# A change to a kernel

A Trainium2 kernel in Tile. Each change is traced through the code before it is run; then its result is given, and at the end why.

## The inputs

From the reference program:

~~~python
D_MODEL = 1024
BATCH = 1
SEQ = 512
DEPTH = 2
HEAD_DIM = 64
BLOCK = 128
LRU_WIDTH = D_MODEL // 2
LRU_BLOCKS = 8
LRU_BLOCK = LRU_WIDTH // LRU_BLOCKS
CONV_WIDTH = 4
LRU_C = 8.0
FOX_HEADS = (D_MODEL // 2) // HEAD_DIM
DIL_HEADS = (D_MODEL // 2) // HEAD_DIM
DIL_PATTERN = ((128, 1), (512, 4), (2048, 16))
SWA_Q_HEADS = (D_MODEL // 2) // HEAD_DIM
SWA_KV_HEADS = 2
SWA_WINDOW = 128
MEM_LEN = 256
XA_HEADS = 4
XA_HEAD_DIM = D_MODEL // XA_HEADS
D_FF = 4 * D_MODEL
ROPE_THETA = 10000.0
EPS = 1e-6
N_EVEN = (DEPTH + 1) // 2
N_ODD = DEPTH // 2
FOX_W = FOX_HEADS * HEAD_DIM
DIL_W = DIL_HEADS * HEAD_DIM
SWA_QW = SWA_Q_HEADS * HEAD_DIM
SWA_KW = SWA_KV_HEADS * HEAD_DIM
AB_IN = 2 * LRU_WIDTH + 3 * FOX_W + FOX_HEADS
AB_MIX = LRU_WIDTH + FOX_W
CD_IN = 3 * DIL_W + SWA_QW + 2 * SWA_KW
CD_MIX = DIL_W + SWA_QW
kernel_name = "hybrid_rglru_fox_dilated_swa_trunk"
_drawn_inputs = setup_inputs
def setup_inputs(seed: int = 0) -> dict:
    key = jax.random.key(seed)
    ks = iter(jax.random.split(key, 40))
    f32 = jnp.float32
    def nrm(shape, scale):
        return scale * jax.random.normal(next(ks), shape, f32)
    def gain(shape):
        return 1.0 + 0.05 * jax.random.normal(next(ks), shape, f32)
    a8 = jax.random.uniform(next(ks), (N_EVEN, LRU_WIDTH), f32, 0.9, 0.999)
    a0 = a8 ** (1.0 / LRU_C)
    lru_lambda = jnp.log(a0) - jnp.log1p(-a0)
    return {
        "x": nrm((BATCH, SEQ, D_MODEL), 1.0),
        "mem": nrm((BATCH, MEM_LEN, D_MODEL), 1.0),
        "ab_norm": gain((N_EVEN, D_MODEL)),
        "ab_w_in": nrm((N_EVEN, D_MODEL, AB_IN), D_MODEL ** -0.5),
        "ab_conv_w": nrm((N_EVEN, CONV_WIDTH, LRU_WIDTH), CONV_WIDTH ** -0.5),
        "ab_conv_b": nrm((N_EVEN, LRU_WIDTH), 0.05),
        "lru_w_a": nrm((N_EVEN, LRU_BLOCKS, LRU_BLOCK, LRU_BLOCK), LRU_BLOCK ** -0.5),
        "lru_b_a": nrm((N_EVEN, LRU_WIDTH), 0.05),
        "lru_w_i": nrm((N_EVEN, LRU_BLOCKS, LRU_BLOCK, LRU_BLOCK), LRU_BLOCK ** -0.5),
        "lru_b_i": nrm((N_EVEN, LRU_WIDTH), 0.05),
        "lru_lambda": lru_lambda,
        "fox_b_f": jax.random.uniform(next(ks), (N_EVEN, FOX_HEADS), f32, 1.0, 4.0),
        "ab_w_out": nrm((N_EVEN, AB_MIX, D_MODEL), AB_MIX ** -0.5),
        "cd_norm": gain((N_ODD, D_MODEL)),
        "cd_w_in": nrm((N_ODD, D_MODEL, CD_IN), D_MODEL ** -0.5),
        "cd_sink": nrm((N_ODD, SWA_Q_HEADS), 0.5),
        "cd_w_out": nrm((N_ODD, CD_MIX, D_MODEL), CD_MIX ** -0.5),
        "xa_norm": gain((DEPTH, D_MODEL)),
        "xa_mem_norm": gain((DEPTH, D_MODEL)),
        "xa_w_q": nrm((DEPTH, D_MODEL, D_MODEL), D_MODEL ** -0.5),
        "xa_w_kv": nrm((DEPTH, D_MODEL, 2 * D_MODEL), D_MODEL ** -0.5),
        "xa_w_o": nrm((DEPTH, D_MODEL, D_MODEL), D_MODEL ** -0.5),
        "mlp_norm": gain((DEPTH, D_MODEL)),
        "mlp_w_up": nrm((DEPTH, D_MODEL, D_FF), D_MODEL ** -0.5),
        "mlp_w_down": nrm((DEPTH, D_FF, D_MODEL), D_FF ** -0.5),
        "final_norm": gain((D_MODEL,)),
    }
def setup_inputs(seed=0):
    import zlib
    import numpy as np
    out = dict(_drawn_inputs(seed))
    spreads = {}
    factors = {'lru_b_a': 8.0,
     'lru_b_i': 8.0,
     'cd_norm': 4.137,
     'cd_sink': 37.099,
     'xa_norm': 8.0,
     'xa_mem_norm': 5.948}
    for name, (base, spread) in spreads.items():
        noise = np.random.default_rng([zlib.crc32(name.encode()), seed]).standard_normal(out[name].shape)
        drawn = base * np.exp(spread * noise) if base else spread * noise
        out[name] = __import__('jax').numpy.asarray(drawn.astype(out[name].dtype))
    for name, factor in factors.items():
        out[name] = (out[name] * factor).astype(out[name].dtype)
    return out
~~~

## The kernel

This version passes the check below. Parts that the changes do not touch are left out, as marked.

~~~python
import math
from contextlib import ExitStack
import numpy as np
import concourse.bass as bass
import concourse.tile as tile
from concourse import mybir
F32 = mybir.dt.float32
F32R = mybir.dt.float32r
BF16 = mybir.dt.bfloat16
AF = mybir.ActivationFunctionType
ALU = mybir.AluOpType
AX = mybir.AxisListType
PSUM = bass.MemoryType.PSUM
S = 512
D = 1024
MEM = 256
EPS = 1e-6
NEG = -1e30
_COLS = {}
_N = 0
for _name, _w in [
    ("ab_norm", 8), ("cd_norm", 8), ("xa_norm", 16), ("xa_mem_norm", 16), ("mlp_norm", 16),
# ... lines 23 to 27 left out
NPAR = _N
def build(ctx, tc, a):
    nc = tc.nc
    V, A, G, T, SY = nc.vector, nc.scalar, nc.gpsimd, nc.tensor, nc.sync
    cst = ctx.enter_context(tc.tile_pool(name="cst", bufs=1))
    big = ctx.enter_context(tc.tile_pool(name="big", bufs=1))
    wp = ctx.enter_context(tc.tile_pool(name="wp", bufs=3))
    wk = ctx.enter_context(tc.tile_pool(name="wk", bufs=1))
    sm = ctx.enter_context(tc.tile_pool(name="sm", bufs=4))
    psm = ctx.enter_context(tc.tile_pool(name="psm", bufs=4, space=PSUM))
    pss = ctx.enter_context(tc.tile_pool(name="pss", bufs=2, space=PSUM))
    pst = ctx.enter_context(tc.tile_pool(name="pst", bufs=1, space=PSUM))
    BUFS = {"hgh": 8, "hgl": 8, "acth": 8, "actl": 8, "qkh": 4, "qkl": 4, "vh": 4, "vl": 4,
            "kv": 8, "pth": 4, "ptl": 4}
    cnt = [0]
    def t2k(tag, dt=F32, shape=None):
        cnt[0] += 1
        return wk.tile(shape or [128, 512], dt, tag=tag, name=f"{tag}_{cnt[0]}", bufs=BUFS[tag])
    def pmm():
        cnt[0] += 1
        return psm.tile([128, 512], F32, tag="mm", name=f"mm_{cnt[0]}", bufs=3)
    def psc():
        cnt[0] += 1
        return pss.tile([128, 512], F32, tag="s", name=f"s_{cnt[0]}", bufs=2)
    def ptr():
        cnt[0] += 1
        return pst.tile([128, 512], F32, tag="t", name=f"t_{cnt[0]}", bufs=2)
    def ppv():
        cnt[0] += 1
        return pst.tile([128, 512], F32, tag="pv", name=f"pv_{cnt[0]}", bufs=1)
    def small(w, tag="sm", bufs=6, dt=F32):
        cnt[0] += 1
        return sm.tile([128, w], dt, tag=f"{tag}{w}", name=f"{tag}_{cnt[0]}", bufs=bufs)
    par = cst.tile([128, NPAR], F32, name="par")
    SY.dma_start(out=par, in_=a["par"])
    def col(name, i):
        c = _COLS[name] + i
        return par[:, c:c + 1]
    hT = big.tile([128, 8, S], F32, name="hT")
    started = []
    first = wp.tile([128, 1024], F32, tag="wr", name="wr_first", bufs=2)
# ... lines 69 to 73 left out
    ident = cst.tile([128, 128], F32, name="ident")
    SY.dma_start(out=ident, in_=a["ident"])
    ones = cst.tile([128, 2], F32R, name="ones")
# ... lines 77 to 79 left out
    ready, now = {}, [0.0]
    def step(c, f, need=(), give=()):
        return (c, f, need, give)
    def emit(s):
        c, f, need, give = s
        now[0] = max([now[0], *(ready[x] for x in need)])
        f()
        now[0] += c
        for x, late in give:
            ready[x] = now[0] + late
    def run(steps):
        for s in steps:
            emit(s)
    def merge(*lists):
        tot = [max(sum(s[0] for s in x), 1e-9) for x in lists]
        at = [0] * len(lists)
        done = [0.0] * len(lists)
        while True:
            left = [i for i in range(len(lists)) if at[i] < len(lists[i])]
            if not left:
                return
            when = {i: max([0.0, *(ready.get(x, 1e9) for x in lists[i][at[i]][2])]) for i in left}
            can = [i for i in left if when[i] <= now[0]]
            if can:
                i = min(can, key=lambda i: (done[i] + 0.5 * lists[i][at[i]][0]) / tot[i])
            else:
                i = min(left, key=lambda i: when[i])
                assert when[i] < 1e8, lists[i][at[i]][2]
            s = lists[i][at[i]]
            at[i] += 1
            done[i] += s[0]
            emit(s)
    def hi_lo(hi, lo, src, scale=None):
        if scale is None:
            A.activation(out=hi, in_=src, func=AF.Copy)
            V.tensor_tensor(out=lo, in0=src, in1=hi.bitcast(F32), op=ALU.subtract)
        else:
            A.activation(out=hi, in_=src, func=AF.Copy, scale=scale)
            V.scalar_tensor_tensor(out=lo, in0=src, scalar=scale, in1=hi.bitcast(F32),
                                   op0=ALU.mult, op1=ALU.subtract)
    def chunk(src):
        cnt[0] += 1
        i = cnt[0]
        started.append(i)
        with tc.high_priority(100 if len(started) > 4 else 0):
            raw = wp.tile([128, 1024], F32, tag="wr", name=f"wr_{i}", bufs=2)
            h = wp.tile([128, 1024], F32R, tag="wh", name=f"wh_{i}", bufs=3)
            lo = wp.tile([128, 1024], F32R, tag="wl", name=f"wl_{i}", bufs=3)
            SY.dma_start(out=raw, in_=src)
            hi_lo(h, lo, raw)
        return h, lo
    def mm3(ps, wh, wl, xh, xl, start, stop):
        T.matmul(ps, lhsT=wh, rhs=xh, start=start, stop=False)
        T.matmul(ps, lhsT=wh, rhs=xl, start=False, stop=False)
        T.matmul(ps, lhsT=wl, rhs=xh, start=False, stop=stop)
    def proj(src, xs, after, n=S, ks=range(8), need=(), give=(), bank=None):
        st = {}
        def f(k):
            def g():
                if not st:
                    st["ps"] = (bank or pmm)()[:, :n]
                    st["w"] = [c.rearrange("p (k m) -> p k m", k=8) for c in (src if type(src) is tuple else chunk(src))]
                h, lo = st["w"]
                mm3(st["ps"], h[:, k, :], lo[:, k, :], xs[k][0], xs[k][1], k == ks[0], k == ks[-1])
                if k == ks[-1]:
                    after(st["ps"])
            return g
        return [step(0.65 * n / S, f(k), need[k] if len(need) == 8 else need if k == ks[0] else (), give if k == ks[-1] else ()) for k in ks]
    def proj2(src, xs, k0, afters, need=()):
        st = {}
        def f(e, k):
            def g():
                if "w" not in st:
                    st["w"] = [c.rearrange("p (e k m) -> p e k m", e=2, k=4) for c in chunk(src)]
                if k == 0:
                    st["ps"] = pmm()
                h, lo = st["w"]
                x = xs[k0 + k]
                mm3(st["ps"], h[:, e, k, :], lo[:, e, k, :], x[0], x[1], k == 0, k == 3)
                if k == 3:
                    afters[e](st["ps"])
            return g
        return [step(0.65, f(e, k), need[k] if need else ()) for e in range(2) for k in range(4)]
    def proj_v(srcs, xs, rstd, out, nb=4, tags=("vh", "vl"), give=()):
        st = {}
        def f(kk, k2):
            def g():
                if not st:
                    st["ps"] = [pmm() for _ in range(min(nb, 3))] + [psc() for _ in range(nb - 3)]
                if k2 == 0:
                    st["w"] = [c.rearrange("p (k m) -> p k m", k=2) for c in chunk(srcs[kk])]
                h, lo = st["w"]
                k = 2 * kk + k2
                for b in range(nb):
                    c = slice(b * 128, (b + 1) * 128)
                    xh, xl = xs[k][0][:, c], xs[k][1][:, c]
                    T.matmul(st["ps"][b], lhsT=xh, rhs=h[:, k2, :], start=k == 0, stop=False)
                    T.matmul(st["ps"][b], lhsT=xh, rhs=lo[:, k2, :], start=False, stop=False)
                    T.matmul(st["ps"][b], lhsT=xl, rhs=h[:, k2, :], start=False, stop=k == 7)
                if k == 7:
                    for b in range(nb):
                        o = (t2k(tags[0], F32R), t2k(tags[1], F32R))
                        hi_lo(o[0], o[1], st["ps"][b], scale=None if rstd is None else rstd()[:, b:b + 1])
                        out.append(o)
            return g
        return [step(0.65 * nb, f(kk, k2), (), give if (kk, k2) == (3, 1) else ()) for kk in range(4) for k2 in range(2)]
    def split_h(e, gname, gi):
        h, lo = t2k("hgh", F32R), t2k("hgl", F32R)
        hi_lo(h, lo, hT[:, e, :], scale=col(gname, gi))
        return h, lo
    class Stats:
        def __init__(self, nb=4):
            cnt[0] += 1
            self.nb, self.n, self.i = nb, nb * 128, cnt[0]
            self.ssq = wk.tile([128, S], F32, tag="ssq", name=f"ssq_{self.i}", bufs=1)[:, :self.n]
        def square(self, out, src, eng):
            if eng is A:
                A.activation(out=out, in_=src, func=AF.Square)
            else:
                eng.tensor_tensor(out=out, in0=src, in1=src, op=ALU.mult)
        def add(self, e, src, sq=A, eng=G):
            n = self.n
            if e == 0:
                self.square(self.ssq, src, sq)
            elif e < 7:
                q = wk.tile([128, S], F32, tag="sq", name=f"sq_{self.i}_{e}", bufs=2)[:, :n]
                self.square(q, src, sq)
                eng.tensor_tensor(out=self.ssq, in0=self.ssq, in1=q, op=ALU.add)
                if e == 6:
                    self.a = (t2k("kv", F32R)[:, :n], t2k("kv", F32R)[:, :n])
                    hi_lo(self.a[0], self.a[1], self.ssq)
            else:
                self.b = (t2k("kv", F32R)[:, :n], t2k("kv", F32R)[:, :n])
                A.activation(out=self.b[0], in_=src, func=AF.Square)
                q = wk.tile([128, S], F32, tag="sq", name=f"sq_{self.i}_{e}", bufs=2)[:, :n]
                V.tensor_tensor(out=q, in0=src, in1=src, op=ALU.mult)
                V.tensor_tensor(out=self.b[1], in0=q, in1=self.b[0].bitcast(F32), op=ALU.subtract)
        def rstd(self):
            nb = self.nb
            ps = ptr()
            parts = (*self.a, *self.b)
            for b in range(nb):
                for i, x in enumerate(parts):
                    T.matmul(ps[:, 2 * b:2 * b + 2], lhsT=x[:, b * 128:(b + 1) * 128], rhs=ones,
                             start=i == 0, stop=i == 3)
            ms = small(4)
            V.tensor_scalar(out=ms[:, :nb], in0=ps[:, :2 * nb].rearrange("p (b t) -> p b t", t=2)[:, :, 0],
                            scalar1=1.0 / D, scalar2=EPS, op0=ALU.mult, op1=ALU.add)
            self.r = small(4, tag="rstd")
            G.tensor_tensor(out=self.r[:, :nb], in0=ms[:, :nb], in1=half_neg[:, :nb], op=ALU.pow)
            return self.r
    half_neg = cst.tile([128, 4], F32, name="half_neg")
    G.memset(half_neg, -0.5)
    def spread(r, nb=4):
        ps = ptr()
        for b in range(nb):
            T.matmul(ps[:, b * 128:(b + 1) * 128], lhsT=r[:, b:b + 1].to_broadcast([128, 128]),
                     rhs=ident, start=True, stop=True)
        return ps
    Rt = cst.tile([128, S], F32, name="Rt")
# ... lines 240 to 253 left out
    def abs_of(out, z, w, tag):
        V.tensor_scalar(out=out, in0=z, scalar1=-1.0, scalar2=None, op0=ALU.mult)
        V.tensor_tensor(out=out, in0=out, in1=z, op=ALU.max)
    def soft(p, i, ps, bias, dens, sink=None):
# ... lines 258 to 269 left out
    def to_pt(blocks, n):
        ps = ptr()
        for src, c in blocks:
            T.transpose(ps[:, c:c + 128], src, ident)
        h, lo = t2k("pth", F32R), t2k("ptl", F32R)
        hi_lo(h[:, :n], lo[:, :n], ps[:, :n])
        return h, lo
    def evac_half(y, r0, ps):
        A.activation(out=y[0][r0:r0 + 64, :], in_=ps[r0:r0 + 64, :], func=AF.Copy)
        V.tensor_tensor(out=y[1][r0:r0 + 64, :], in0=ps[r0:r0 + 64, :],
                        in1=y[0][r0:r0 + 64, :].bitcast(F32), op=ALU.subtract)
    class Head:
        def __init__(self, name, hh, qk, vs, vcol, bias, y, mask_diag=None, window=False, sink=None, need_s=(),
                     need_v=(), give_s=(), give_y=()):
            self.name, self.need_s, self.need_v, self.give_s, self.give_y = name, need_s, need_v, give_s, give_y
            self.hh, self.qk, self.vs, self.vcol, self.bias, self.y = hh, qk, vs, vcol, bias, y
            self.mask, self.window, self.sink = mask_diag, window, sink
            self.k0 = [max(0, i - 1) if window else 0 for i in range(4)]
            self.w = [128 * (i + 1 - self.k0[i]) for i in range(4)]
            self.off = [sum(self.w[:i]) for i in range(4)]
        def score(self, i):
            if i == 3:
                cnt[0] += 1
                self.P = wk.tile([128, 1280], F32, tag="p", name=f"p_{cnt[0]}", bufs=2)
# ... lines 294 to 304 left out
        def tr(self, j):
            if j == 3:
                self.pt = {}
            iq = range(j, min(4, j + 2) if self.window else 4)
            bl = []
            for i in iq:
                c = self.off[i] + (j - self.k0[i]) * 128
                bl.append((self.P[:, c:c + 128], (i - j) * 128))
            self.pt[j] = (*to_pt(bl, 128 * len(bl)), 128 * len(bl))
        def pv(self, j):
            if j == 3:
                self.po = ppv()
            h, lo, n = self.pt[j]
            v, c = self.vs()[j], self.vcol
            vh, vl = v[0][:, c:c + 128], v[1][:, c:c + 128]
            o = self.po[:, j * 128:j * 128 + n]
            kw = {"skip_group_check": True}
            T.matmul(o, lhsT=vh, rhs=h[:, :n], start=(j == 3), stop=False, **kw)
            T.matmul(o, lhsT=vh, rhs=lo[:, :n], start=False, stop=False, **kw)
            T.matmul(o, lhsT=vl, rhs=h[:, :n], start=False, stop=(j == 0), **kw)
            if j == 0:
                evac_half(self.y(), 64 * self.hh, self.po)
        def steps(self, prev):
            c = 3 / 2400.0
            s = [step(self.w[i] * c, lambda i=i: self.score(i), self.need_s if i == 3 else (),
                      [(("P", self.name, i), 4.0), *(self.give_s if i == 0 else ())]) for i in (3, 2, 1, 0)]
            if prev is None:
                return s
            t, p = prev.out_steps()
            return [t[0], s[0], t[1], p[0], s[1], t[2], p[1], s[2], t[3], p[2], s[3], p[3]]
        def out_steps(self):
            c = 3 / 2400.0
            iq = [range(j, min(4, j + 2) if self.window else 4) for j in range(4)]
            t = [step(len(iq[j]) * 0.11, lambda j=j: self.tr(j), [("P", self.name, i) for i in iq[j]],
                      [(("T", self.name, j), 2.0)]) for j in (3, 2, 1, 0)]
            p = [step(len(iq[j]) * 128 * c, lambda j=j: self.pv(j), [("T", self.name, j), *self.need_v],
                      self.give_y if j == 0 else ()) for j in (3, 2, 1, 0)]
            return t, p
        def tail(self):
            t, p = self.out_steps()
            return [t[0], t[1], p[0], t[2], p[1], t[3], p[2], p[3]]
    def add_h(e, ps):
        V.tensor_tensor(out=hT[:, e, :], in0=hT[:, e, :], in1=ps, op=ALU.add)
    def new_h(e, gname, gi, hg, st):
        if gname is not None:
            hg.append(split_h(e, gname, gi + e))
        st.add(e, hT[:, e, :])
    def out_half(src, ys, half, then=None, need=()):
        def after(e):
            def f(ps):
                add_h(e, ps)
                if then is not None:
                    then(e)
            return f
        return [proj2(src[half * 4 + e2], ys, 4 * half, (after(2 * e2), after(2 * e2 + 1)), need)
                for e2 in range(4)]
    def mixer0():
        st = Stats()
        hg = []
        w0 = tuple(wp.tile([128, 1024], F32R, tag=t, name=f"{t}_first", bufs=3) for t in ("wh", "wl"))
        for e in range(8):
            hg.append(split_h(e, "ab_norm", e))
            if e in (0, 2):
                c = slice(e * 256, e * 256 + 512)
                hi_lo(w0[0][:, c], w0[1][:, c], first[:, c])
            if e == 5:
                w1 = chunk(a["ab_w_in"][1])
        sp4 = cst.tile([128, 4], F32, name="sp4")
        sp8 = cst.tile([128, 4], F32, name="sp8")
        def softplus():
            lam = par[:, _COLS["lam"]:_COLS["lam"] + 4]
            al = small(4, tag="lru")
            abs_of(al, lam, 4, "lru")
            el = small(4, tag="lru")
            A.activation(out=el, in_=al, func=AF.Exp, scale=-1.0)
            sp = small(4, tag="lru")
            log1p_of(sp, el, 4, "lru")
# ... lines 382 to 385 left out
            V.tensor_scalar(out=sp8, in0=sp, scalar1=-8.0, scalar2=None, op0=ALU.mult)
        psu, us, gates, rs_, is_, gs, ys = {}, {}, {}, {}, {}, {}, []
        gw = []
        def conv(b):
            u = t2k("kv")
            V.tensor_tensor(out=u, in0=psu.pop(b), in1=Rt, op=ALU.mult)
            uc = t2k("kv")
            A.activation(out=uc, in_=u, func=AF.Identity, scale=col("conv_w", 12 + b), bias=col("conv_b", b))
            for sft in (1, 2, 3):
                V.scalar_tensor_tensor(out=uc[:, sft:], in0=u[:, :S - sft], scalar=col("conv_w", (3 - sft) * 4 + b),
                                       in1=uc[:, sft:], op0=ALU.mult, op1=ALU.add)
            uh, ul = t2k("pth", F32R), t2k("ptl", F32R)
            hi_lo(uh, ul, uc)
            us[b] = (uc, uh, ul)
        def gate(b):
            uc, uh, ul = us.pop(b)
            if not gw:
                gw.extend(c.rearrange("p (g m) -> p g m", g=8) for c in chunk(a["lru_w"]))
            pa = pmm()
            mm3(pa, gw[0][:, b, :], gw[1][:, b, :], uh, ul, True, True)
            r, ii = t2k("acth"), t2k("actl")
            A.activation(out=r, in_=pa, func=AF.Sigmoid, bias=col("b_a", b))
            pi = pmm()
            mm3(pi, gw[0][:, 4 + b, :], gw[1][:, 4 + b, :], uh, ul, True, True)
            A.activation(out=ii, in_=pi, func=AF.Sigmoid, bias=col("b_i", b))
            V.tensor_tensor(out=ii, in0=ii, in1=uc, op=ALU.mult)
            rs_[b], is_[b] = r, ii
        def gelu_in(b, ps):
            g = t2k("qkh" if b < 2 else "qkl")
            V.tensor_tensor(out=g, in0=ps, in1=Rt, op=ALU.mult)
            gs[b] = g
        def recur():
# ... lines 418 to 420 left out
            for b in range(4):
                th, r = t2k("kv"), rs_[b]
                A.activation(out=th, in_=r, func=AF.Tanh, scale=sp4[:, b:b + 1])
                A.activation(out=r, in_=r, func=AF.Exp, scale=sp8[:, b:b + 1])
                V.scalar_tensor_tensor(out=th, in0=r, scalar=1.0, in1=th, op0=ALU.add, op1=ALU.mult)
                V.tensor_scalar(out=r, in0=th, scalar1=-1.0, scalar2=1.0, op0=ALU.mult, op1=ALU.add)
                V.scalar_tensor_tensor(out=th, in0=r, scalar=1.0, in1=th, op0=ALU.add, op1=ALU.mult)
                mv.append(th)
            for b in range(4):
                A.activation(out=mv[b], in_=mv[b], func=AF.Sqrt)
            for b in range(4):
# ... lines 432 to 435 left out
                hi_lo(y[0], y[1], mv[b])
                ys.append(y)
        def stash(b):
            def f(ps):
                psu[b] = ps
            return f
        def u_proj(b, bank=None):
            return proj(a["ab_w_in"][b], hg, stash(b), bank=bank)
        fx = {}
        def f_proj():
            fw = cst.tile([128, 8, 16], F32R, name="fw")
            hi_lo(fw[:, :, 0:8], fw[:, :, 8:16], fraw)
            ps = pmm()
            for k in range(8):
                T.matmul(ps[:16, :], lhsT=fw[:, k, :], rhs=hg[k][0], start=(k == 0), stop=False)
                T.matmul(ps[:16, :], lhsT=fw[:, k, :], rhs=hg[k][1], start=False, stop=(k == 7))
            fx["t"] = t2k("kv")
            A.activation(out=fx["t"][:16, :], in_=ps[:16, :], func=AF.Copy)
        def f_log():
            ps = ptr()
            for b in range(4):
                T.transpose(ps[:, b * 16:(b + 1) * 16], fx["t"][:16, b * 128:(b + 1) * 128], ident[:16, :16])
            f2 = small(64, tag="f2", bufs=1)
            A.activation(out=f2, in_=ps[:, :64], func=AF.Copy)
            z = small(32, tag="f", bufs=6)
            f3 = f2.rearrange("p (b t h) -> p b t h", b=4, t=2)
            z3 = z.rearrange("p (b h) -> p b h", b=4)
            V.tensor_tensor(out=z3, in0=f3[:, :, 0, :], in1=f3[:, :, 1, :], op=ALU.add)
            V.tensor_tensor(out=z3, in0=z3, in1=st.r.rearrange("p (b o) -> p b o", o=1).to_broadcast([128, 4, 8]),
                            op=ALU.mult)
            bf = par[:, _COLS["b_f"]:_COLS["b_f"] + 8].rearrange("p (o h) -> p o h", o=1).to_broadcast([128, 4, 8])
            V.tensor_tensor(out=z3, in0=z3, in1=bf, op=ALU.add)
            az = small(32, tag="f", bufs=6)
            abs_of(az, z, 32, "f")
            A.activation(out=az, in_=az, func=AF.Exp, scale=-1.0)
            lf = small(32, tag="f", bufs=6)
            log1p_of(lf, az, 32, "f")
            V.scalar_tensor_tensor(out=lf, in0=z, scalar=0.0, in1=lf, op0=ALU.min, op1=ALU.subtract)
            fx["lf"] = tuple(small(32, tag=f"lf{i}", bufs=1, dt=F32R) for i in range(2))
            hi_lo(*fx["lf"], lf)
        ch = cst.tile([40, S], F32R, tag="chdm", name="ch")
        G.memset(ch.bitcast(F32), 0.0)
        self_ = cst.tile([40, 8], F32, name="self")
        sel = cst.tile([40, 8], F32R, name="sel")
        identb = cst.tile([128, 128], BF16, name="identb")
        cmask = cst.tile([128, 128], BF16, name="cmask")
        fraw = t2k("kv")[:, :64].rearrange("p (k m) -> p k m", k=8)
        def consts():
            trif, tri_ = (wk.tile([128, 1280], t, tag="p", name=f"tri_{t}", bufs=2) for t in (F32, F32R))
            SY.dma_start(out=trif[:, :S], in_=a["tri"])
            V.tensor_copy(tri_[:, :S], trif[:, :S])
            fx["tri"] = tri_
            SY.dma_start(out=fraw, in_=a["f_w"])
            SY.dma_start(out=self_, in_=a["sel"])
            V.tensor_copy(sel, self_)
            V.tensor_copy(identb, ident)
            cmf = t2k("kv")[:, :128]
            SY.dma_start(out=cmf, in_=a["cmask"])
            V.tensor_copy(cmask, cmf)
        def f_sum():
            ps = pmm()
            for b in range(4):
                for i, part in enumerate(fx["lf"]):
                    T.matmul(ps[:8, b * 128:], lhsT=part[:, b * 8:(b + 1) * 8], rhs=fx["tri"][:, :S - b * 128],
                             start=(b == 0 and i == 0), stop=(b == 3 and i == 1))
            A.activation(out=ch[0:8, :], in_=ps[:8, :], func=AF.Copy, scale=-8.0)
            V.scalar_tensor_tensor(out=ch[32:40, :], in0=ps[:8, :], scalar=-8.0, in1=ch[0:8, :].bitcast(F32),
                                   op0=ALU.mult, op1=ALU.subtract)
        def bias(head):
            def f():
                ps = psc()
                T.matmul(ps, lhsT=sel[:, head:head + 1].to_broadcast([40, 128]), rhs=ch, start=True, stop=True)
                B = t2k("kv")
                A.activation(out=B, in_=ps, func=AF.Copy)
                return lambda i: B[:, :128 * (i + 1)]
            return f
        qks = {}
        def qk_proj(p):
            def after(c):
                def f(ps):
                    t = t2k("kv")
                    V.tensor_tensor(out=t, in0=ps, in1=Rt, op=ALU.mult)
                    x = (t2k("qkh", F32R), t2k("qkl", F32R))
                    hi_lo(x[0], x[1], t)
                    qks.setdefault(p, []).append(x)
                return f
            need = [("S", p - 2)] if p >= 2 else ()
            return [*proj(a["ab_w_in"][8 + p], hg, after(0), need=need, give=[(("q", p), 3.0)]),
                    *proj(a["ab_w_in"][12 + p], hg, after(1), give=[(("k", p), 3.0)])]
        vs = []
        run(proj(w0, hg, stash(0)))
        for e in range(8):
            st.add(e, hT[:, e, :], sq=G, eng=V)
        run(proj(w1, hg, stash(1)))
        run(u_proj(2))
        softplus()
        consts()
        st.rstd()
        run(u_proj(3, psc))
        A.activation(out=Rt, in_=spread(st.r), func=AF.Copy)
        conv(0)
        conv(1)
        run(proj(a["ab_w_in"][4], hg, lambda ps: gelu_in(0, ps), bank=psc))
        gate(0)
        conv(2)
        f_proj()
        run(proj(a["ab_w_in"][5], hg, lambda ps: gelu_in(1, ps)))
        gate(1)
        conv(3)
        f_log()
        run(proj(a["ab_w_in"][6], hg, lambda ps: gelu_in(2, ps)))
        gate(2)
        run(proj(a["ab_w_in"][7], hg, lambda ps: gelu_in(3, ps)))
        gate(3)
        recur()
        run(proj_v(a["ab_v"], hg, lambda: st.r, vs))
        f_sum()
        run(qk_proj(0))
        yb = []
        def y_of(p):
            def f():
                while len(yb) <= p:
                    yb.append((t2k("acth", F32R), t2k("actl", F32R)))
                return yb[p]
            return f
        heads = [Head(h, h % 2, lambda p=h // 2: qks[p], lambda: vs, 128 * (h // 2), bias(h), y_of(h // 2),
                      mask_diag=lambda: (identb, cmask), need_s=[("q", h // 2), ("k", h // 2)],
                      give_s=[(("S", h // 2), 0.5)]) for h in range(8)]
        return heads, ys, yb, qk_proj
    Rm = cst.tile([128, MEM], F32, name="Rm")
    def mem_tiles():
        out = []
        for e in range(4):
            m = t2k("kv")
            SY.dma_start(out=m.rearrange("p (k s) -> p k s", k=2),
                         in_=a["memT"][e * 256:(e + 1) * 256, :].rearrange("(k p) s -> p k s", p=128))
            out.append(m)
        return [out[e // 2][:, (e % 2) * MEM:(e % 2 + 1) * MEM] for e in range(8)]
    def mem_stats():
        st = Stats(nb=2)
        for e, m in enumerate(mem_tiles()):
            st.add(e, m)
        return st
    def mem_parts(li):
        out = []
        for e, m in enumerate(mem_tiles()):
            if e % 2 == 0:
                h, lo = t2k("vh", F32R), t2k("vl", F32R)
            c = slice((e % 2) * MEM, (e % 2 + 1) * MEM)
            V.scalar_tensor_tensor(out=m, in0=m, scalar=col("xa_mem_norm", li * 8 + e), in1=Rm,
                                   op0=ALU.mult, op1=ALU.mult)
            hi_lo(h[:, c], lo[:, c], m)
            out.append((h[:, c], lo[:, c]))
        return out
    def cross(li, hg, st, mp):
        vv, ks, qs, sc, os_ = {0: [], 1: []}, {}, {}, {}, []
        def v_proj(hp):
            return proj_v(a["xa_v"][(li * 2 + hp) * 4:(li * 2 + hp) * 4 + 4], mp, None, vv[hp], nb=2,
                          tags=("kv", "kv") if hp == 0 else ("pth", "ptl"), give=[(("xv", hp), 2.5)])
        def k_proj(h):
            def after(d):
                def f(ps):
                    if d == 0:
                        ks[h] = (t2k("kv", F32R), t2k("kv", F32R))
                    hi_lo(ks[h][0][:, d * MEM:(d + 1) * MEM], ks[h][1][:, d * MEM:(d + 1) * MEM], ps)
                return f
            return [x for d in range(2) for x in proj(a["xa_k"][li * 8 + 2 * h + d], mp, after(d), n=MEM,
                                                      give=[(("xk", h, d), 2.0)])]
        def q_proj(h):
            def after(ps):
                q = (t2k("qkh", F32R), t2k("qkl", F32R))
                hi_lo(q[0], q[1], ps)
                qs.setdefault(h, []).append(q)
            return [x for d in range(2) for x in proj(a["xa_q"][li * 8 + 2 * h + d], hg, after,
                                                      give=[(("xq", h, d), 2.0)])]
        def scale():
            st.rstd()
            sc["p"], sc["n"] = small(4, tag="r16"), small(4, tag="r16")
            V.tensor_scalar(out=sc["p"], in0=st.r, scalar1=1.0 / 16, scalar2=None, op0=ALU.mult)
            V.tensor_scalar(out=sc["n"], in0=st.r, scalar1=-1.0 / 16, scalar2=None, op0=ALU.mult)
        Ps, PTs = {}, {}
        def score(h, i2):
            def f():
                if i2 == 0:
                    cnt[0] += 1
                    Ps[h] = wk.tile([128, 1280], F32, tag="p", name=f"p_{cnt[0]}", bufs=2)
                (kh, kl), q = ks[h], qs[h]
                ps = psc()
                for i in (2 * i2, 2 * i2 + 1):
                    o = ps[:, (i % 2) * MEM:(i % 2 + 1) * MEM]
                    c = slice(i * 128, (i + 1) * 128)
                    for d in range(2):
                        kc = slice(d * MEM, (d + 1) * MEM)
                        mm3(o, q[d][0][:, c], q[d][1][:, c], kh[:, kc], kl[:, kc], d == 0, d == 1)
                mx = small(2, tag="mx")
                V.tensor_reduce(out=mx, in_=ps.rearrange("p (b m) -> p b m", b=2), axis=AX.X, op=ALU.max)
                V.tensor_tensor(out=mx, in0=mx, in1=sc["n"][:, 2 * i2:2 * i2 + 2], op=ALU.mult)
                den = small(2, tag="dn")
                for i in (2 * i2, 2 * i2 + 1):
                    c = slice((i % 2) * MEM, (i % 2 + 1) * MEM)
                    A.activation(out=Ps[h][:, i * MEM:(i + 1) * MEM], in_=ps[:, c], func=AF.Exp,
                                 scale=sc["p"][:, i:i + 1], bias=mx[:, i % 2:i % 2 + 1],
                                 accum_out=den[:, i % 2:i % 2 + 1])
                V.reciprocal(out=den, in_=den)
                for i in (2 * i2, 2 * i2 + 1):
                    p = Ps[h][:, i * MEM:(i + 1) * MEM]
                    V.tensor_scalar(out=p, in0=p, scalar1=den[:, i % 2:i % 2 + 1], scalar2=None, op0=ALU.mult)
            return f
        def tr(h, m):
            def f():
                PTs[h, m] = to_pt([(Ps[h][:, i * MEM + m * 128:i * MEM + (m + 1) * 128], i * 128)
                                   for i in range(4)], 512)
            return f
        def pv(h, d):
            def f():
                po = ppv()
                vc = slice((h % 2) * 256 + d * 128, (h % 2) * 256 + (d + 1) * 128)
                for m in range(2):
                    v = vv[h // 2][m]
                    mm3(po, v[0][:, vc], v[1][:, vc], PTs[h, m][0], PTs[h, m][1], m == 0, m == 1)
                o = (t2k("acth", F32R), t2k("actl", F32R))
                hi_lo(o[0], o[1], po)
                os_.append(o)
            return f
        def sc_steps(h):
            need = [(x, h, d) for x in ("xk", "xq") for d in range(2)]
            return [step(1.28, score(h, i), need, [(("xP", h, i), 4.0)]) for i in range(2)]
        def out_steps(h):
            return [*(step(0.45, tr(h, m), [("xP", h, 0), ("xP", h, 1)], [(("xT", h, m), 2.0)]) for m in range(2)),
                    *(step(1.28, pv(h, d), [("xT", h, 0), ("xT", h, 1), ("xv", h // 2)], [(("xo", h, d), 2.0)])
                      for d in range(2))]
        for x in [k for k in ready if k[0] in ("xk", "xq", "xv", "xP", "xT", "xo")]:
            del ready[x]
        run(k_proj(0))
        run(v_proj(0))
        scale()
        run(q_proj(0))
        att = sc_steps(0)
        fill = k_proj(1)
        for h in range(1, 4):
            fill += q_proj(h)
            if h < 3:
                fill += [*(v_proj(1) if h == 1 else []), *k_proj(h + 1)]
            o = out_steps(h - 1)
            x = sc_steps(h)
            att += [o[0], o[1], o[2], o[3], *x]
        merge(att, fill)
        return os_, out_steps(3)
    def mlp(li, hg, st0, gname, gi, st):
        nhg = []
        def after_up(qd, f, hid):
            def fn(ps):
                r = t2k("kv")
                A.activation(out=r, in_=ps, func=AF.Relu)
                tg = ("acth", "actl") if qd % 2 == 0 else (("qkh", "qkl") if f < 4 else ("vh", "vl"))
                h, lo = t2k(tg[0], F32R), t2k(tg[1], F32R)
                A.activation(out=h, in_=r, func=AF.Square)
                V.tensor_tensor(out=r, in0=r, in1=r, op=ALU.mult)
                V.tensor_tensor(out=lo, in0=r, in1=h.bitcast(F32), op=ALU.subtract)
                hid.append((h, lo))
            return fn
        def after_down(qd, e):
            def fn(ps):
                t = t2k("kv")
                V.tensor_tensor(out=t, in0=ps, in1=Rt, op=ALU.mult)
                V.tensor_tensor(out=hT[:, e, :], in0=hT[:, e, :], in1=t, op=ALU.add)
                if qd == 3:
                    new_h(e, gname, gi, nhg, st)
            return fn
        for qd in range(4):
            hid = []
            for f in range(8):
                run(proj(a["mlp_up"][li * 32 + qd * 8 + f], hg, after_up(qd, f, hid)))
                if qd == 0 and f == 0:
                    st0.rstd()
                if qd == 0 and f == 2:
                    r2 = small(4, tag="r2")
                    V.tensor_tensor(out=r2, in0=st0.r, in1=st0.r, op=ALU.mult)
                    A.activation(out=Rt, in_=spread(r2), func=AF.Copy)
            for e in range(8):
                run(proj(a["mlp_down"][(li * 4 + qd) * 8 + e], hid, after_down(qd, e)))
        return nhg
    def mixer1(hg, st):
        cosR = cst.tile([128, S], F32, name="cosR")
        SY.dma_start(out=cosR, in_=a["cos"])
        sinR = cst.tile([128, S], F32, name="sinR")
        SY.dma_start(out=sinR, in_=a["sin"])
        dm = cst.tile([128, S], F32, tag="chdm", name="dm")
        SY.dma_start(out=dm, in_=a["dmask"])
        sw = cst.tile([128, 256], F32, name="sw")
        SY.dma_start(out=sw, in_=a["smask"])
        nsink = small(8, tag="sink", bufs=1)
        V.tensor_scalar(out=nsink, in0=par[:, _COLS["sink"]:_COLS["sink"] + 8], scalar1=-1.0, scalar2=None,
                        op0=ALU.mult)
        def tables():
            st.rstd()
            A.activation(out=Rt, in_=spread(st.r), func=AF.Copy)
            V.tensor_tensor(out=cosR, in0=cosR, in1=Rt, op=ALU.mult)
            V.tensor_tensor(out=sinR, in0=sinR, in1=Rt, op=ALU.mult)
        qk, raws = {}, {}
        def rope_raw(name):
            def f(ps):
                raw = t2k("kv")
                A.activation(out=raw, in_=ps, func=AF.Copy)
                swp = t2k("kv")
                for b in range(4):
                    o = b ^ 1
                    SY.dma_start(out=swp[b * 32:(b + 1) * 32, :], in_=raw[o * 32:(o + 1) * 32, :])
                raws[name] = (raw, swp)
            return f
        def rope_fin(name):
            raw, swp = raws.pop(name)
            V.tensor_tensor(out=raw, in0=raw, in1=cosR, op=ALU.mult)
            V.tensor_tensor(out=swp, in0=swp, in1=sinR, op=ALU.mult)
            V.tensor_tensor(out=raw, in0=raw, in1=swp, op=ALU.add)
            h, lo = t2k("qkh", F32R), t2k("qkl", F32R)
            hi_lo(h, lo, raw)
            qk[name] = (h, lo)
        def rope(c, name, need=()):
            fins.append(step(0.0, lambda: rope_fin(name), [("raw", name)], [(("qk", name), 3.0)]))
            return proj(a["cd_w_in"][c], hg, rope_raw(name), need=need, give=[(("raw", name), 5.0)])
        fins = []
        vd, vc = [], {}
        def v_proj(c, tags, dst):
            st = {}
            def after(ps):
                st["t"] = t2k("kv")
                V.tensor_tensor(out=st["t"], in0=ps, in1=Rt, op=ALU.mult)
            def tok():
                ps = ptr()
                for b in range(4):
                    T.transpose(ps[:, b * 128:(b + 1) * 128], st["t"][:, b * 128:(b + 1) * 128], ident)
                if tags is None:
                    h, lo = (wk.tile([128, S], F32R, tag="sq", name=f"vd_{i}", bufs=2) for i in range(2))
                else:
                    h, lo = t2k(tags[0], F32R), t2k(tags[1], F32R)
                hi_lo(h, lo, ps)
                dst.extend((h[:, b * 128:(b + 1) * 128], lo[:, b * 128:(b + 1) * 128]) for b in range(4))
            fins.append(step(0.45, tok, [("raw", c)], [(("v", c), 2.5)]))
            return proj(a["cd_w_in"][c], hg, after, give=[(("raw", c), 2.0)])
        ys = {}
        def y_of(p):
            def f():
                if p not in ys:
                    ys[p] = (t2k("acth", F32R), t2k("actl", F32R))
                return ys[p]
            return f
        heads = []
        for p in range(4):
            for hh in range(2):
                head = p + 4 * hh
                heads.append(Head((p, hh, "d"), hh, lambda p=p: (qk[f"d{p}"], qk["kd"]), lambda: vd, 0,
                                  lambda: lambda i: sw[:, 0 if i else 128:], y_of(4 + p), window=True,
                                  sink=(col("sink", head), nsink[:, head:head + 1]),
                                  need_s=[("qk", f"d{p}"), ("qk", "kd")], need_v=[("v", 13)],
                                  give_s=[(("S", f"d{p}"), 0.5)], give_y=[(("y", 4 + p), 2.0)] if hh else ()))
        for h in range(8):
            p = h // 2
            heads.append(Head((h, "c"), h % 2, lambda p=p: (qk[f"q{p}"], qk[f"k{p}"]), lambda p=p: vc[p], 0,
                              lambda: lambda i: dm[:, (3 - i) * 128:], y_of(p),
                              need_s=[("qk", f"q{p}"), ("qk", f"k{p}")], need_v=[("v", 14 + p)],
                              give_s=[(("S", f"c{p}"), 0.5)], give_y=[(("y", p), 2.0)] if h % 2 else ()))
        att, prev = [], None
        for h in heads:
            att += h.steps(prev)
            prev = h
        wo = out_half(a["cd_w_out"], ys, 1, need=[[("y", 4 + k)] for k in range(4)])
        for p in range(4):
            vc[p] = []
        def q(p, *need):
            return rope(p, f"q{p}", [("S", x) for x in need])
        def k(p, *need):
            return rope(4 + p, f"k{p}", [("S", x) for x in need])
        def v(p):
            return v_proj(14 + p, ("vh", "vl"), vc[p])
        def d(p, *need):
            return rope(8 + p, f"d{p}", [("S", x) for x in need])
        kd = rope(12, "kd")
        lead = [*kd, *d(0), *v_proj(13, None, vd), *d(1)]
        lead.insert(12, step(0.5, tables))
        fill = [*v(0), *d(2), *v(1), *d(3, "d0"), *q(0, "d1"), *k(0, "d2"), *v(2), *q(1, "d3"), *k(1, "d3"), *wo[0],
                *q(2, "c0"), *k(2, "c0"), *v(3), *q(3, "c1"), *k(3, "c1"), *wo[1], *wo[2], *wo[3]]
        merge(lead, fins[:1])
        merge([*att, *prev.tail()], fill, fins[1:])
        return ys
    for li in range(2):
        w_out = a["ab_w_out" if li == 0 else "cd_w_out"]
        if li == 0:
            heads, ya, yb, qk_proj = mixer0()
            prev = None
            wo = out_half(w_out, ya, 0)
            att = []
            for h in heads:
                att += h.steps(prev)
                prev = h
            merge([*att, *prev.tail()], [*qk_proj(1), *wo[0], *qk_proj(2), *wo[1], *qk_proj(3), *wo[2], *wo[3]])
            ys = [*ya, *yb]
            ms = mem_stats()
        else:
            ys = mixer1(hg, st)
        st, hg = Stats(), []
        wo = out_half(w_out, ys, 1 - li, lambda e: new_h(e, "xa_norm", li * 8, hg, st))
        run(wo[0])
        if li == 0:
            ms.rstd()
            A.activation(out=Rm, in_=spread(ms.r, nb=2)[:, :MEM], func=AF.Copy)
        mp = mem_parts(li)
        for x in wo[1:]:
            run(x)
        os_, last = cross(li, hg, st, mp)
        st, hg2 = Stats(), []
        def after_o(e):
            def f(ps):
                add_h(e, ps)
                new_h(e, "mlp_norm", li * 8, hg2, st)
            return f
        need = [[("xo", k // 2, k % 2)] for k in range(8)]
        wo = [proj(a["xa_w_o"][li * 8 + e], os_, after_o(e), need=need) for e in range(8)]
        merge(last, [*wo[0][:6], *wo[1][:6]])
        run([*wo[0][6:], *wo[1][6:]])
        for e in range(2, 8):
            run(wo[e])
        st2 = Stats()
        hg = mlp(li, hg2, st, "cd_norm" if li == 0 else None, 0, st2)
        st = st2
    st.rstd()
    A.activation(out=Rt, in_=spread(st.r), func=AF.Copy)
# ... lines 863 to 866 left out
def _by_col(w):
    n = w.shape[1]
    return w.reshape(8, 128, n // 128, 128).transpose(2, 1, 0, 3).reshape(n // 128, 128, 1024)
def _by_row(w):
    return w.reshape(4, 2, 128, 512).transpose(0, 2, 1, 3).reshape(4, 128, 1024)
def _by_half(w):
    return w.reshape(2, 4, 128, 4, 2, 128).transpose(0, 3, 2, 4, 1, 5).reshape(8, 128, 1024)
def _cols(v):
    return np.asarray(v).reshape(-1, 128).T
# ... lines 876 to 898 left out
def kernel(**x):
# ... lines 900 to 914 left out
    def put(name, v):
        par[:, _COLS[name]:_COLS[name] + v.shape[1]] = v
# ... lines 917 to 951 left out
    for k, v in arrays.items():
        aps[k[3:]] = nc.dram_tensor(k, v.shape, mybir.dt.from_np(v.dtype), kind="ExternalInput").ap()
    aps["out"] = nc.dram_tensor("out_0", (D, S), F32, kind="ExternalOutput").ap()
# ... lines 955 to 959 left out
~~~

## The check

Each version is built for the chip and then run in the instruction-level simulator with its race detector on. The run must end, and the outputs must be finite and agree with the reference within bounds. A version can fail by a data race, a semaphore race, a deadlock, NaN or inf, wrong values, a read of memory that it has not written, or a refusal by the build. The simulator fills memory that was never written with NaN and refuses most reads of bytes that still belong to an earlier tile. Tile gives a tile its slot at its first write; tiles of one tag take their slots in the order in which the code first writes them, while other ready work may be reordered; a deadlock over slots is found when the kernel is built.

## Change 1, to the kernel above

~~~diff
--- before.py
+++ after.py
@@ -152,12 +152,12 @@
                 if "w" not in st:
                     st["w"] = [c.rearrange("p (e k m) -> p e k m", e=2, k=4) for c in chunk(src)]
                 if k == 0:
-                    st["ps"] = pmm()
+                    st[e] = pmm()
                 h, lo = st["w"]
                 x = xs[k0 + k]
-                mm3(st["ps"], h[:, e, k, :], lo[:, e, k, :], x[0], x[1], k == 0, k == 3)
+                mm3(st[e], h[:, e, k, :], lo[:, e, k, :], x[0], x[1], k == 0, k == 3)
                 if k == 3:
-                    afters[e](st["ps"])
+                    afters[e](st[e])
             return g
         return [step(0.65, f(e, k), need[k] if need else ()) for e in range(2) for k in range(4)]
     def proj_v(srcs, xs, rstd, out, nb=4, tags=("vh", "vl"), give=()):
@@ -358,6 +358,20 @@
             return f
         return [proj2(src[half * 4 + e2], ys, 4 * half, (after(2 * e2), after(2 * e2 + 1)), need)
                 for e2 in range(4)]
+    class Both:
+        def __init__(self, x, y):
+            self.x, self.y = x, y
+        def __getitem__(self, i):
+            return self.x[i] if i < 4 else self.y[i - 4]
+    def out_late(src, ys, half, gname, gi, hg, st):
+        def then(e):
+            new_h(e, gname, gi, hg, st)
+        w = out_half(src, ys, half, then, [[("y", 4 * half + k)] for k in range(4)])
+        x = [*w[0], *w[1]]
+        first, rest = [], []
+        for i, y in enumerate(x):
+            (first if i < 12 and i % 4 < 3 else rest).append(y)
+        return first, [*rest, *w[2], *w[3]]
     def mixer0():
         st = Stats()
         hg = []
@@ -452,6 +466,9 @@
             fx["t"] = t2k("kv")
             A.activation(out=fx["t"][:16, :], in_=ps[:16, :], func=AF.Copy)
         def f_log():
+            with tc.high_priority(400):
+                f_log_()
+        def f_log_():
             ps = ptr()
             for b in range(4):
                 T.transpose(ps[:, b * 16:(b + 1) * 16], fx["t"][:16, b * 128:(b + 1) * 128], ident[:16, :16])
@@ -560,7 +577,8 @@
             return f
         heads = [Head(h, h % 2, lambda p=h // 2: qks[p], lambda: vs, 128 * (h // 2), bias(h), y_of(h // 2),
                       mask_diag=lambda: (identb, cmask), need_s=[("q", h // 2), ("k", h // 2)],
-                      give_s=[(("S", h // 2), 0.5)]) for h in range(8)]
+                      give_s=[(("S", h // 2), 0.5)],
+                      give_y=[(("y", 4 + h // 2), 2.0)] if h % 2 else ()) for h in range(8)]
         return heads, ys, yb, qk_proj
     Rm = cst.tile([128, MEM], F32, name="Rm")
     def mem_tiles():
@@ -664,12 +682,11 @@
             return [*(step(0.45, tr(h, m), [("xP", h, 0), ("xP", h, 1)], [(("xT", h, m), 2.0)]) for m in range(2)),
                     *(step(1.28, pv(h, d), [("xT", h, 0), ("xT", h, 1), ("xv", h // 2)], [(("xo", h, d), 2.0)])
                       for d in range(2))]
-        for x in [k for k in ready if k[0] in ("xk", "xq", "xv", "xP", "xT", "xo")]:
-            del ready[x]
+        ready.clear()
+        run(q_proj(0))
         run(k_proj(0))
+        scale()
         run(v_proj(0))
-        scale()
-        run(q_proj(0))
         att = sc_steps(0)
         fill = k_proj(1)
         for h in range(1, 4):
@@ -716,6 +733,7 @@
                 run(proj(a["mlp_down"][(li * 4 + qd) * 8 + e], hid, after_down(qd, e)))
         return nhg
     def mixer1(hg, st):
+        ready.clear()
         cosR = cst.tile([128, S], F32, name="cosR")
         SY.dma_start(out=cosR, in_=a["cos"])
         sinR = cst.tile([128, S], F32, name="sinR")
@@ -816,8 +834,10 @@
         fill = [*v(0), *d(2), *v(1), *d(3, "d0"), *q(0, "d1"), *k(0, "d2"), *v(2), *q(1, "d3"), *k(1, "d3"), *wo[0],
                 *q(2, "c0"), *k(2, "c0"), *v(3), *q(3, "c1"), *k(3, "c1"), *wo[1], *wo[2], *wo[3]]
         merge(lead, fins[:1])
-        merge([*att, *prev.tail()], fill, fins[1:])
-        return ys
+        st1, hg1 = Stats(), []
+        wo2 = out_late(a["cd_w_out"], ys, 0, "xa_norm", 8, hg1, st1)
+        merge([*att, *prev.tail()], [*fill, *wo2[0]], fins[1:])
+        return st1, hg1, wo2
     for li in range(2):
         w_out = a["ab_w_out" if li == 0 else "cd_w_out"]
         if li == 0:
@@ -828,20 +848,21 @@
             for h in heads:
                 att += h.steps(prev)
                 prev = h
-            merge([*att, *prev.tail()], [*qk_proj(1), *wo[0], *qk_proj(2), *wo[1], *qk_proj(3), *wo[2], *wo[3]])
-            ys = [*ya, *yb]
+            ys = Both(ya, yb)
+            st, hg1 = Stats(), []
+            wo2 = out_late(w_out, ys, 1, "xa_norm", 0, hg1, st)
+            merge([*att, *prev.tail()],
+                  [*qk_proj(1), *wo[0], *qk_proj(2), *wo[1], *qk_proj(3), *wo[2], *wo[3], *wo2[0]])
             ms = mem_stats()
         else:
-            ys = mixer1(hg, st)
-        st, hg = Stats(), []
-        wo = out_half(w_out, ys, 1 - li, lambda e: new_h(e, "xa_norm", li * 8, hg, st))
-        run(wo[0])
+            st, hg1, wo2 = mixer1(hg, st)
+        hg = hg1
+        run(wo2[1][:8])
         if li == 0:
             ms.rstd()
             A.activation(out=Rm, in_=spread(ms.r, nb=2)[:, :MEM], func=AF.Copy)
+        run(wo2[1][8:])
         mp = mem_parts(li)
-        for x in wo[1:]:
-            run(x)
         os_, last = cross(li, hg, st, mp)
         st, hg2 = Stats(), []
         def after_o(e):
~~~

### Trace

1. Hunks in diff order.
- `proj2`: the PSUM handle is keyed by `e` instead of `"ps"`; tag `mm` (3 banks).
- `Both`, `out_late`: list view over `ya`/`yb`; the 16 steps of two `proj2` pairs are split into `first` and `rest`. Tags `mm`, `wh`, `wl`.
- `f_log`: body wrapped in `tc.high_priority(400)`. Tags `t`, `f2`, `f`, `lf`.
- mixer0 heads: odd heads give `("y", 4 + h // 2)`.
- `cross`: `ready.clear()`, new order q, k, `scale`, v. Tags `kv`, `qkh`, `mm`, `t`.
- `mixer1`: `ready.clear()`, stats and `wo2` made inside, `wo2[0]` appended to `fill`.
- Main loop: `Both(ya, yb)`, `Stats()` made before `mem_stats()`, `mem_parts` moved behind all of `wo2`. Tags `ssq`, `sq`, `kv`, `vh`, `vl`.

2. The split of `out_late`. `proj2` yields e=0 k=0..3, then e=1 k=0..3. So x[0..3] is w0 e0, x[4..7] w0 e1, x[8..11] w1 e0, x[12..15] w1 e1. `first` takes i = 0,1,2,4,5,6,8,9,10, and `rest` takes 3,7,11,12..15. Would the old single `"ps"` have been overwritten when e=1 begins before e=0 ends? With `st[e] = pmm()` the keys are 0, 1 and `"w"`, so i=3 uses `st[0]` and i=7 uses `st[1]`. w1 has its own `st`. Each group keeps `start` at k=0 and `stop` at k=3.

3. PSUM. Three groups stay open at the end of `first`, one per `mm` bank. The pools total 3+2+2+1 = 8 banks. By the Trainium skill's PSUM page, a start matmul clears written bits in its own bank × quadrants; the three open groups lie in three separate banks, so no sum is reset. Does anything else ask for `pmm` while all three are held? After `wo2[0]` in the merge only attention remains: `bias` uses `psc`, `to_pt` uses `ptr`, `pv` uses `ppv`, and `tok` uses `ptr`. Before `rest`, `mem_stats` uses no PSUM. The next `pmm` is i=12, after i=3, 7 and 11 whose `add_h` readers free their banks. Before `wo2[0]`, every `fill` projection has reached its last k, so its bank is read by its own `after`. No wait on a later step forms.

4. Weight slots. w0's pair is taken at i=0 and held to i=7; w1's is taken at i=8 and held to i=15. That is two of three `wh`/`wl` slots. `w[2]` takes the third. The next, `w[3]`, reuses w0's slot, whose readers are earlier. This closes.

5. Readiness for li=0. `first` needs `("y",4)`, `("y",5)`, `("y",6)`. `give_y` is emitted on `pv` with j=0 of odd heads: head 1 gives 4, head 3 gives 5, head 5 gives 6, head 7 gives 7. An even head creates `yb[p]` and fills rows 0:64; the odd head fills rows 64:128 before the give. `Both[4]` is `yb[0]` and `Both[6]` is `yb[2]`, read inside the step and hence after creation. If `fill` reaches i=0 early, `ready.get(x, 1e9)` parks it and `att` goes on, since its remaining needs are produced by its own list or by the `qk_proj` steps already emitted. `rest` needs key 7 through `emit`'s `ready[x]`; the merge runs everything, including head 7's tail, before `run(wo2[1][:8])`. No KeyError and no assert.

6. li=1. `ready.clear()` at the start of `mixer1` removes the stale `("y",4..7)` that would otherwise release `wo` before the `"d"` heads have run. `half` is 0 here, needs are `("y",0..3)`, and `"c"` heads give `("y", p)` for odd h. `ys` is the dict, so `xs[0 + k]` finds keys 0..3. All entries of `fill` and `fins` that attention depends on stand ahead of `wo2[0]` or in other lists. `gi` is 8, equal to `li * 8`, and the previous half was `1 - li` = 0. These match.

7. The `ssq` tag, `bufs=1`. In li=0 the tile() for `st` is made before the one for `ms`. Does the later-called `ms` tile wait on the earlier one? The slot goes at first write. `ms.add(0)` writes first; its last reader is `hi_lo(self.a[0], self.a[1], self.ssq)` at e=6. `st.add(0)` comes at i=3 in `rest`, later in code. The order of first writes is ms, st, with no overlap that must persist. In li=1 `tables` has consumed the old statistics' `a` and `b`, and `st1` is first written after the merge.

8. The `sq` tag in li=1 also holds the two `vd` tiles. `new_h` occurs only with k=3, so only in `rest`, after every `"d"` head. Likewise `hgh`/`hgl` (8 slots) are first rewritten in `rest`, after all projections from the old `hg`.

9. The `kv` tag, 8 slots, li=0. `mem_stats`: 4 mem tiles, then `ms.a` 2, `ms.b` 2, making 8. `run(wo2[1][:8])` covers i=3, 7, 11, 12..15 and the first step of `w[2]`: `new_h` for e=0..3, which uses `sq`, not `kv`. Then `ms.rstd()` reads the four. e=6 and e=7 take 4 for `st`, in slots of the consumed mem tiles. `mem_parts` takes 4 more, in slots of `ms.a`/`ms.b`; their readers are the `ms.rstd` matmuls, already issued. `Rm` is written before `mem_parts` reads it. In li=1 `Rm` persists in `cst`.

10. `cross`. q_proj(0) uses `mm`, `qkh`, `qkl`. k_proj(0) takes 2 `kv`, freed by the memory tiles after `hi_lo`. Held: 4 + 2. `scale()` frees the 4. v_proj(0) takes 4, held 6; ks[1] makes 8. This demand before `scale` is smaller than with v first. `sc["n"]` exists before `score`. `ready.clear()` precedes every xq/xk/xv give; `last` needs only keys given inside `cross`, and `wo` needs xo keys also given there, with the last four in `last` itself.

11. `vh`/`vl` for `mem_parts`: 4 pairs, from `vs` or `vc` tiles whose heads are finished. The move behind the projections adds no holder.

12. `f_log` priority. Does priority 400 move it ahead of its producers? It reads `fx["t"]` and `st.r`, tile dependencies that stay tracked. Its `t` tile is third after those of `rstd` and `spread`; first writes of the tag keep code order, and neither of those depends on `f_log`. The `f` tiles have 6 slots; `log1p_of` is partly left out, but its calls and count are untouched. The two `lf` tiles are single-use. No cycle shows.

13. Operands: no instruction form is new; space is unchanged, as no pool or tag grows. `hT` additions for each e in `wo` and `wo2` go through `add_h` on tracked tiles, so reordering keeps the sums. `Both` is only indexed, never iterated. `score`, `soft`, `recur` and the host part are partly left out and not changed.

14. Weighing. No fault was found on any printed line. The riskiest new access is the set of three groups kept open across the attention tail in all three `mm` banks; it is closed by `rest` beginning with i=3, 7, 11 before the next `pmm()`, and by attention using only `psc`, `ptr` and `ppv`. The remaining risk is a slot order brought about by priority 400. The forecast is that the version passes.

Verdict before the run: it passes the check (chance of passing: 88 in 100).

### Result

The version passed the check.

## Why change 1 passed

A near version read memory that it had not written, or went out of bounds:

~~~text
RuntimeError: Attempt to read data for sbuf tensor acth_1199_7359 (id: 1203) accessed memory that's potentially conflicting with
  - acth_793_5072 (line 45, 
~~~

From that version to this one:

~~~diff
--- before.py
+++ after.py
@@ -683,6 +683,5 @@
                     *(step(1.28, pv(h, d), [("xT", h, 0), ("xT", h, 1), ("xv", h // 2)], [(("xo", h, d), 2.0)])
                       for d in range(2))]
-        for x in [k for k in ready if k[0] in ("xk", "xq", "xv", "xP", "xT", "xo")]:
-            del ready[x]
+        ready.clear()
         run(q_proj(0))
         run(k_proj(0))
@@ -735,4 +734,5 @@
         return nhg
     def mixer1(hg, st):
+        ready.clear()
         cosR = cst.tile([128, S], F32, name="cosR")
         SY.dma_start(out=cosR, in_=a["cos"])
@@ -835,6 +835,4 @@
                 *q(2, "c0"), *k(2, "c0"), *v(3), *q(3, "c1"), *k(3, "c1"), *wo[1], *wo[2], *wo[3]]
         merge(lead, fins[:1])
-        for i in range(4):
-            ready.pop(("y", i), None)
         st1, hg1 = Stats(), []
         wo2 = out_late(a["cd_w_out"], ys, 0, "xa_norm", 8, hg1, st1)
~~~

The easiest place to break is the readiness table. The change makes mixer0's odd heads give `("y", 4 + h // 2)`, keys 4 to 7. In `mixer1` those names gate `wo[0]`, through `need=[[("y", 4 + k)] for k in range(4)]`. `merge` starts a step whose needs are all in `ready`, so leftover layer-0 keys would let these projections be written before the layer-1 `"d"` heads fill their `y` tiles. Each such tile is filled in halves by `evac_half`, rows 0:64 and then 64:128.

The near version removed only the cross-attention keys in `cross` and popped only `("y", i)` for `i in range(4)`. Keys 4 to 7 survived. Its message names a read of an `acth` tile whose bytes may still belong to an earlier `acth` tile. The likely case is a `y` tile whose odd half was not yet written, since a missing one would give a KeyError; the printed message does not name the reading instruction.

`ready.clear()` in `cross` already drops keys 4 to 7 during layer 0, and the clear in `mixer1` repeats this. The kernel before the change gave no `y` keys in mixer0, so nothing stale existed. The deciding rule is how Tile tracks dependencies: a read is tracked against writes already emitted, so emission order must put both halves first. The message shows the refusal.

The trace in hindsight. The forecast was right. Step 6 decided it, naming stale `("y",4..7)` as what would release `wo` too early. One statement there is false: "`ready.clear()` at the start of `mixer1` removes the stale `("y",4..7)`". The layer-0 call of `cross` has already removed them with its own clear, so none of the four is left when `mixer1` starts. Step 10 also miscounts: `last` is `out_steps(3)`, whose two `pv` steps give only two `xo` keys, so the last two and not the last four of the eight come from `last`; the conclusion is unchanged. Step 14 ranked the three open PSUM groups as the riskiest access, while the near version failed on the keys. Step 12 left `log1p_of` unseen; the pass settles its open doubt about priority 400 for build and simulator only. A run on a chip is not run.

To carry over. When a change adds entries to a readiness table that persists across layers, list every later need with the same key and find the line that removes the old entry before that need is tested.
